# A change to a kernel

A Trainium2 kernel in raw Bass. Each change is traced through the code before it is run; then its result is given, and at the end why.

## The inputs

From the reference program:

~~~python
D_MODEL = 1024
BATCH = 1
SEQ = 512
DEPTH = 2
GRID_W = 64
CTX_LEN = 256
N_EVEN = (DEPTH + 1) // 2
N_ODD = DEPTH // 2
NORM_EPS = 1e-6
N_MOD = 6
SSD_WIDTH = D_MODEL
SSD_HEAD_DIM = 64
SSD_HEADS = SSD_WIDTH // SSD_HEAD_DIM
SSD_STATE = 128
SSD_GROUPS = 2
SSD_CONV = 3
SSD_CHUNK = 128
SSD_XBC = SSD_WIDTH + 2 * SSD_GROUPS * SSD_STATE
DT_PROJ_SCALE = 0.1
HY_WIDTH = D_MODEL
HY_SHORT = 3
HY_BANDS = 16
HY_EMB = 1 + 2 * HY_BANDS
HY_FFN = 64
HY_FAST_DECAY = 0.3
HY_SLOW_DECAY = 1.5
HY_DECAY_TARGET = 1e-2
COL_XBC = SSD_WIDTH
COL_DT = COL_XBC + SSD_XBC
COL_HY = COL_DT + 2 * SSD_HEADS
IN_COLS = COL_HY + 3 * HY_WIDTH
MIX_WIDTH = SSD_WIDTH + HY_WIDTH
ATTN_HEAD_DIM = 64
ATTN_Q_HEADS = 16
ATTN_KV_HEADS = 4
ATTN_GROUP = ATTN_Q_HEADS // ATTN_KV_HEADS
ATTN_Q_WIDTH = ATTN_Q_HEADS * ATTN_HEAD_DIM
ATTN_KV_WIDTH = ATTN_KV_HEADS * ATTN_HEAD_DIM
QKV_COLS = ATTN_Q_WIDTH + 2 * ATTN_KV_WIDTH
ATTN_SCALE = ATTN_HEAD_DIM ** -0.5
WINDOW = 128
ATTN_BLOCK = 128
~~~

The reference program's inputs, by name, type and shape:

~~~text
x: float32 [1, 512, 1024]
c: float32 [1, 1024]
ctx: float32 [1, 256, 1024]
c_ctx: float32 [1024]
ada_w: float32 [2, 1024, 6144]
ada_b: float32 [2, 6144]
norm1_g: float32 [2, 1024]
norm2_g: float32 [2, 1024]
hy_in_w: float32 [1, 1024, 5664]
ssd_conv_w: float32 [1, 3, 1536]
ssd_conv_b: float32 [1, 1536]
ssd_dt_bias: float32 [1, 2, 16]
ssd_a_log: float32 [1, 2, 16]
ssd_d: float32 [1, 16]
ssd_norm_g: float32 [1, 1024]
hy_conv_w: float32 [1, 3, 3072]
hy_conv_b: float32 [1, 3072]
hy_w1: float32 [1, 33, 64]
hy_b1: float32 [1, 64]
hy_w2: float32 [1, 64, 64]
hy_b2: float32 [1, 64]
hy_w3: float32 [1, 64, 64]
hy_b3: float32 [1, 64]
hy_w4: float32 [1, 64, 2048]
hy_freq: float32 [1, 3, 64]
hy_bias: float32 [1, 1024]
hy_out_w: float32 [1, 2048, 1024]
attn_qkv_w: float32 [1, 1024, 1536]
attn_sinks: float32 [1, 16]
attn_out_w: float32 [1, 1024, 1024]
ffn_w_in: float32 [2, 1024, 5632]
ffn_w_out: float32 [2, 2816, 1024]
final_g: float32 [1024]
~~~

## The kernel

This version passes the check below. Parts that the changes do not touch are left out, as marked.

~~~python
import concourse.bass as bass
import numpy as np
from concourse import mybir
from contextlib import ExitStack
D = 1024
LAT, CTX = 512, 256
TOK = LAT + CTX
P = 128
KT = D // P
HEADS, HD, GROUPS, STATE = 16, 64, 2, 128
XBC_BLKS = (D + 2 * GROUPS * STATE) // P
HY_FFN, HY_BANDS = 64, 16
# ... lines 13 to 18 left out
EPS = 1e-6
# ... lines 20 to 28 left out
SEGS = ((0, LAT), (LAT, TOK))
# ... lines 30 to 36 left out
VEC_W = _at
IDENT, ONES, KGTJ, KLTJ, LE, GE, ROT, MLEFT, MRIGHT = range(9)
# ... lines 39 to 51 left out
    for layer in range(2):
# ... lines 53 to 59 left out
JOBS, AT = weight_jobs()
# ... lines 61 to 64 left out
    for kind, layer, _ in JOBS:
# ... lines 66 to 80 left out
G0 = AT["out0"]
# ... lines 82 to 93 left out
class Count:
    def __init__(self, eng, sem):
        self.eng, self.sem, self.n, self.i, self.per = eng, sem, 0, None, 0
# ... lines 97 to 102 left out
    def link(self, ins):
        self.eng.wait_ge(self.sem, self.inc(ins))
# ... lines 105 to 112 left out
def build_kernel(nc, A, out):
# ... lines 114 to 119 left out
    with ctx:
        def sb(name, shape):
            return ctx.enter_context(nc.sbuf_tensor(name, shape, f32))
        def sem(name):
            return ctx.enter_context(nc.semaphore(name))
        x_at = -(-nc.sbuf_base // 32) * 32
        Xt = sb("residual", [P, KT * TOK])
        X = Xt[:, :].rearrange("p (k t) -> p k t", k=KT)
        hn_at = -(-nc.sbuf_base // 32) * 32
        HNt = sb("normed", [P, KT * TOK])
        w_at = -(-nc.sbuf_base // 32) * 32
        W = sb("weights", [P, SLOTS, JT, P])
        C = sb("consts", [P, 9, P])
        V = sb("vectors", [P, VEC_W])
        MOD = sb("mods", [P, 2, 48, 2])
        GA = sb("gains", [P, 4, KT, 2])
        CS = sb("silu_c", [P, KT, 2])
        Tt = sb("temps", [P, 4 * TOK])
        r_at = -(-nc.sbuf_base // 32) * 32
        R = sb("phase", [P, 29184])
# ... lines 140 to 142 left out
        SPU = sb("softplus_tmp", [P, 2, 192])
# ... lines 144 to 147 left out
        WDH, WDL = part("w_dt_hi", spu_at, 0, KT, 32), part("w_dt_lo", wd_at, 0, KT, 32)
        HNH0 = part("normed_first_hi", x_at, 0, KT, TOK)
# ... lines 150 to 152 left out
        HNL = part("normed_lo", hn_at, 0, KT, TOK)
# ... lines 154 to 157 left out
        HN = HNt[:, :].rearrange("p (k t) -> p k t", k=KT)
        T = Tt[:, :].rearrange("p (k t) -> p k t", k=4)
        def region(at, *dims):
            n = 1
            for d in dims:
                n *= d
            names = "abcd"[:len(dims)]
            ap = R[:, at:at + n]
            if len(dims) == 1:
                return ap
            return ap.rearrange(f"p ({' '.join(names)}) -> p {' '.join(names)}",
                                **{names[i]: dims[i] for i in range(1, len(dims))})
        def inside(base, at, *dims):
            n = 1
            for d in dims:
                n *= d
            names = "abcd"[:len(dims)]
            ap = base[:, at:at + n]
            if len(dims) == 1:
                return ap
            return ap.rearrange(f"p ({' '.join(names)}) -> p {' '.join(names)}",
                                **{names[i]: dims[i] for i in range(1, len(dims))})
        KS = region(0, 2, 6, D)
        UT = region(12288, 6, KT, P)
# ... lines 182 to 184 left out
        SD = region(17408, 2, 6, 512)
        W4 = region(23552, 2 * D)
        HF = inside(Xt, 0, 3, TOK)
        WIN = inside(HNt, 0, 6, 512)
        INV = inside(HNt, 3072, 2, 512)
# ... lines 190 to 195 stand in the diff
        ZT = inside(Xt, 2560, TOK)
        Z = region(0, KT, TOK)
        XBC = region(18432, XBC_BLKS, TOK)
        XT_ = region(6144, 6, KT, P)
        BT = region(27648, 6, 2, P)
        QT = region(0, KT, LAT)
# ... lines 202 to 208 left out
        AST = region(14336, 256)
# ... lines 210 to 216 left out
        BST = [inside(HNt, 5120, 4, P), spare[:, 1024:1536].rearrange("p (a b) -> p a b", a=4)]
        CBM = inside(HNt, 5632, 2, 2, P)
        HST = inside(Tt, 0, 2, 1024)
        DTS = inside(Tt, 2048, 1024)
        DTP = DTS[:, 0:192].rearrange("p (t h) -> p t h", t=6)
# ... lines 222 to 234 stand in the diff
        def dvec(name, base, i, step=1):
            at = i * step + (_cols[name] + base)
            return V[:, bass.ds(at, 1)] if not isinstance(at, int) else V[:, at:at + 1]
        w_loaded = [[sem(f"w_loaded{s}{b}") for b in range(2)] for s in range(SLOTS)]
        w_hi, w_lo = sem("weights_hi_ready"), sem("weights_lo_ready")
        blocks_done = sem("blocks_done")
        pair_free = [sem(f"pair_free{u}") for u in range(3)]
        a_ch, v_ch, g_ch = sem("act_order"), sem("dve_order"), sem("pool_order")
        x_in, c_in, v_in, small_in, t3_in, t4_in, win_in, rope_in = (
            sem(n) for n in ("x_in", "c_in", "v_in", "small_in", "t3_in", "t4_in", "win_in", "rope_in"))
        silu_c, mods_a, mods_b = sem("silu_c_ready"), sem("mods_a_ready"), sem("mods_b_ready")
        gains_ready = sem("gains_ready")
        names = """filter_bias filter_mm filter_arg filter_reduced filter_sin
# ... lines 248 to 250 left out
            x_stored xt_mm xt_copied dt_mm dt_abs dt_exp dt_ready dec_mm dec_ready dx_ready states_zero
            step_at step_seg step_exp step_mc step_y step_cb step_cbm step_xdt step_xde step_st step_added
            step_state step_b yz_ready yn_ready
# ... lines 254 to 260 stand in the diff
         u_ready, tp_mm, tp_copied, u_mm, u_prod, p_ready, inv_mm, g_ready,
         xs_ready, xt_mm, xt_copied, dt_mm, dta_raw, sp_exp, dt_a, dec_mm, dec_ready, dx_ready, st_zero,
         s_at, s_seg, s_exp, s_mc, s_y, s_cb, s_cbm, s_xdt, s_xde, s_st, s_yadd,
         s_stf, s_bst, yz_ready, yn_ready,
# ... lines 265 to 271 stand in the diff
            eng.wait_ge(pair_free[PLAN[gs[0]][b][0]], along([PLAN[g][b][1] + 1 for g in gs], i))
        def loops(eng, n, body, chain=None, per=0):
# ... lines 274 to 304 left out
        def _(sp):
            def load(gs, i, old):
                s = gs[0] % SLOTS
                for b in range(2):
                    if old == "steps":
                        sp.wait_ge(s_y, 4 * STEPS)
                    if old in ("product", "steps"):
                        sp.wait_ge(blocks_done, along([2 * (g - SLOTS) + 1 + b for g in gs], i))
# ... lines 313 to 316 left out
            def run(first, end, old):
                full = (end - first) // SLOTS
                def turn(i):
                    for r in range(SLOTS):
                        load([first + n * SLOTS + r for n in range(full)], i, old)
                loops(sp, full, turn)
                for g in range(first + full * SLOTS, end):
                    load([g], 0, old)
# ... lines 325 to 335 left out
        def _(pe):
            mm = pe.matmul
# ... lines 338 to 347 left out
            def tiles(gs, acc, b, n, rhs, segs, first, last, by_tile=None):
# ... lines 349 to 374 left out
            def ada(gs, i):
                for part in range(2):
                    jobs = [g + part for g in gs]
                    s = jobs[0] % SLOTS
                    for b in range(2):
                        half_ready(jobs, i, b)
                        if part == b == 0 and not (len(gs) == 1 and PAIR[gs[0]] == 0):
                            pe.wait_ge(row_copied, along([PAIR[g] for g in gs], i))
# ... lines 383 to 386 left out
                        ins.then_inc(blocks_done, 1)
            def flips(gs, i):
                pe.wait_ge(row_copied, along([PAIR[g] + 1 for g in gs], i))
                row = ROWS[PAIR[gs[-1]] >= 8]
                for q in range(4):
                    col = along([4 * JOBS[g][2] + 2 * q + 96 * JOBS[g][1] for g in gs], i)
                    dst = PS[:, 7, bass.ds(col, 2)] if not isinstance(col, int) else PS[:, 7, col:col + 2]
                    ins = mm(dst, row[0:2, q * P:q * P + P], C[0:2, IDENT, 0:2], start=True, stop=True)
                ins.then_inc(flipped, 1)
            hn = lambda k: (HNH0[:, k, :], HNL[:, k, :])
            def norm_sums(segs=SEGS):
                for k in range(KT):
                    pe.wait_ge(sq_ready, k + 1)
                    for a, b in segs:
# ... lines 401 to 410 stand in the diff
            rows = []
            def fill():
                if rows:
                    flips([rows.pop()], 0)
                if early:
                    rows.append(early.pop(0))
                    ada([rows[0]], 0)
            pe.wait_ge(small_in, 16 * 6)
            for layer in range(3):
                if layer:
                    pe.wait_ge(mlp_sin, layer)
                for a, b in SEGS:
                    if layer == 0:
                        ins = mm(PSF[0:64, a:b], W1S[0:HY_EMB, :], ZT[0:HY_EMB, a:b], start=True, stop=True)
                    else:
# ... lines 426 to 431 stand in the diff
                for t in range(6):
                    n = 6 * c + t
# ... lines 434 to 437 left out
                    for j in range(2):
                        ins = mm(PS[:, 2 * (n % 2) + j, :], HF[0:64, 2, t * P:t * P + P],
                                 W4[0:64, D * j + 512 * c:D * j + 512 * c + 512], start=True, stop=True)
                    ins.then_inc(kg_mm, 1)
                    if t % 2:
# ... lines 443 to 452 stand in the diff
                    L = LAT if lat else CTX
# ... lines 454 to 491 left out
            for c in range(2):
                for f in range(6):
# ... lines 494 to 496 left out
                    if n < 2:
                        pe.wait_ge(pair_free[n % 2], uses(n % 2, AT["x0"]))
# ... lines 499 to 528 left out
            def z_turn(i):
                gs = [AT["z"] + 3 * n for n in range(4)]
                two_blocks(gs, i, hn, between=lambda: flips([g - 2 for g in gs], i))
# ... lines 532 to 537 stand in the diff
                    pe.wait_ge(xs_ready, blk + 1)
                    if blk:
                        pe.wait_ge(xt_copied, blk)
                    for t in range(6):
                        ins = pe.transpose(TP[:, t * P:t * P + P], XBC[:, blk, t * P:t * P + P], C[:, IDENT, :])
                    ins.then_inc(xt_mm, 1)
# ... lines 544 to 565 stand in the diff
            pe.wait_ge(xt_copied, 10)
            for u in range(2):
                pe.wait_ge(pair_free[u], uses(u, AT["out0"]))
# ... lines 569 to 578 left out
            def segs(s, d, b):
# ... lines 580 to 583 left out
                mm(PS[:, 2 * r + 1, :], C[:, ONES, :], AT2[:, r, :], start=True, stop=True).then_inc(s_seg, 1)
            def heads(s, d, b):
# ... lines 586 to 592 left out
                for h in range(4 * b, 4 * b + 4):
                    hh = h - 4 * b
                    acc = PSF[64 * (h % 2):64 * (h % 2) + 64, 3072 + P * (h // 2):3072 + P * (h // 2) + P]
# ... lines 596 to 666 left out
            for t in range(6):
                acc = PSF[:, 2048 + 256 * t:2048 + 256 * t + 256] if t < 4 else PS[:, 7, 256 * (t - 4):256 * (t - 3)]
# ... lines 669 to 683 left out
            def attend(i, first):
                pe.wait_ge(at_q, i + 1)
                def scores(n):
                    b, h = divmod(n, 4)
                    lo, hi = max(b - 1, 0) * P, min(b + 2, 4) * P
# ... lines 689 to 745 left out
            pe.wait_ge(at_otlo, 16)
# ... lines 747 to 751 left out
        def _(act):
# ... lines 753 to 757 left out
            act.dma_start(V[:, 0:VEC_W - 2], A["vec"]).then_inc(v_in, 16)
# ... lines 759 to 764 left out
            act.dma_start(C[:, :, :], A["const"].rearrange("p (a b) -> p a b", a=9)).then_inc(c_in, 16)
            act.dma_start(WIN[:, :, :], A["window"][:, 0, :, :]).then_inc(win_in, 16)
            act.dma_start(BB[:, :], A["hy_bias"][0:1, 0:512].broadcast_to([P, 512])).then_inc(bias_in, 16)
            act.dma_start(C3[:, :, :], A["tab3"].rearrange("p (a b) -> p a b", a=2)).then_inc(t3_in, 16)
            act.dma_start(WD[:, :, :], A["w_dt"]).then_inc(wdt_in, 16)
# ... lines 770 to 773 left out
            def copy_row(gs, i):
                act.wait_ge(blocks_done, along([2 * g + 4 for g in gs], i))
                first = len(gs) == 1 and PAIR[gs[0]] == 0
                if not first:
                    act.wait_ge(flipped, along([PAIR[g] for g in gs], i))
                run(ROWS[PAIR[gs[-1]] >= 8][0:2, :], PS[0:2, 6, :], ACT.Copy).then_inc(row_copied, 1)
            for layer in range(3):
                act.wait_ge(mlp_mm, layer + 1)
                act.wait_ge(fb_ready, 1)
                run(HF[0:64, layer, :], PSF[0:64, 0:TOK], Id, scale=FBV[0:64, layer:layer + 1],
# ... lines 784 to 790 stand in the diff
                    act.wait_ge(kg_sd, n + 1)
                    if n:
                        act.wait_ge(ssq_added, n)
                    run(SQ2[:, :, :], SD[:, :, t, :], ACT.Square).then_inc(kg_sq, 1)
# ... lines 795 to 820 stand in the diff
                if wait:
                    wait()
                u = PLAN[gs[0]][b][0]
                apart()
                run(T[:, tbuf, :], pair(u), Id, scale=blk(wname), bias=blk(bname)).then_inc(cv_act, 1)
# ... lines 826 to 838 left out
            def copy_u(i):
                act.wait_ge(tp_mm, i + 1)
                apart()
                dst = UT[:, :, bass.ds(i, 1) if not isinstance(i, int) else slice(i, i + 1), :]
                run(dst, TP.rearrange("p (t a c) -> p t a c", t=6, a=1), ACT.Copy).then_inc(tp_copied, 1)
# ... lines 844 to 863 left out
            def z_turn(i):
                gs = [AT["z"] + 3 * n for n in range(4)]
                copy_row([g - 2 for g in gs], i)
                for b in range(2):
                    act.wait_ge(blocks_done, along([2 * g + 1 + b for g in gs], i))
                    apart()
                    blk = i * 2 + b
                    dst = Z[:, blk, :] if isinstance(blk, int) else \
                        Z[:, bass.ds(blk, 1), :].rearrange("p a b -> p (a b)")
                    run(dst, pair(b), ACT.Silu).then_inc(pair_free[b], 1)
            loops(act, 4, z_turn)
            def copy_x(blk):
                act.wait_ge(xt_mm, blk + 1)
                if blk < 8:
                    dst = XT_[:, :, blk, :]
                else:
# ... lines 880 to 885 stand in the diff
                    blk = 2 * n + b
                    def free():
                        if blk < 2:
                            act.wait_ge(g_ready, 8)
                    if blk >= 2:
                        act.wait_ge(xs_ready, blk - 1)
                    conv_first([g], 0, b, "scw", "scb", lambda nm: dvec(nm, (12 if nm == "scw" else 0), blk), b, free)
                for b in range(2):
                    blk = 2 * n + b
# ... lines 895 to 912 stand in the diff
                    apart()
                run(BST[d][:, 0:2, :], XBC[:, 8:10, bass.ds(t * P, P)], ACT.Copy)
                run(BST[d][:, 2:4, :], BT[:, bass.ds(t, 1), :, :].rearrange("p a b c -> p (a b) c"),
                    ACT.Copy).then_inc(s_bst, 1)
            def turn(s0, chunks, last):
                for d in range(2):
                    s = s0 + d
                    for b in range(4):
                        if b == 3 and not (last and d == 1):
                            place_b(s + 1, 1 - d, chunks[d + 2])
                        act.wait_ge(s_seg, s * 4 + (b + 1))
                        if not (isinstance(s, int) and s == 0 and b < 2):
# ... lines 925 to 930 stand in the diff
                act.wait_ge(yz_ready, k + 1)
                if k >= 2:
                    act.wait_ge(sq_mm, k - 1)
                run(T[:, k % 2, :], XBC[:, k, :], ACT.Square).then_inc(sq_ready, 1)
# ... lines 935 to 941 stand in the diff
                act.wait_ge(n_mul, KT + k + 1)
# ... lines 943 to 949 stand in the diff
                    name = f"up{layer}{half}"
                    done = FH * (2 * layer + half)
                    def up(gs, i, r):
                        act.wait_ge(blocks_done, along([2 * g + 1 for g in gs], i))
                        act.wait_ge(pair_free[1], along([PLAN[g][1][1] for g in gs], i))
                        run(T[:, 0, lo:hi], pair(0)[:, lo:hi], ACT.Silu).then_inc(pair_free[0], 1)
                        read(gs, i, 1, act)
                        apart()
                        run(at_row(HIDH, r)[:, lo:hi], T[:, 1, lo:hi], ACT.Copy).then_inc(hid_hi, 1)
# ... lines 959 to 965 stand in the diff
                w = LAT if n < 4 else TOK
                for b in range(2):
                    m = 2 * n + b
                    act.wait_ge(blocks_done, 2 * g + 1 + b)
                    if m >= 2:
                        act.wait_ge(q_done, m - 1)
                    run(T[:, b, 0:w], pair(b)[:, 0:w], ACT.Copy).then_inc(pair_free[b], 1)
            g = AT["qkv"] + 5
            act.wait_ge(blocks_done, 2 * g + 2)
            run(VT[:, 0:4, :], PSF[:, 2048:3072].rearrange("p (t c) -> p t c", t=4), ACT.Copy).then_inc(v_done, 1)
            act.wait_ge(blocks_done, 2 * g + 2)
            run(VT[:, 4:6, :], PS[:, 7, :].rearrange("p (t c) -> p t c", t=2), ACT.Copy).then_inc(v_done, 1)
            def attend(i, first):
# ... lines 979 to 985 left out
                run(AST[:, 200:204], V[:, bass.ds(at, 4)], ACT.Copy).then_inc(at_group, 1)
# ... lines 987 to 989 left out
                run(QG[:, :, :], src, ACT.Copy).then_inc(at_q, 1)
                act.wait_ge(at_group, i + 1)
                def probs(n):
# ... lines 993 to 1001 left out
                    run(PR[:, r, 0:w], PSF[:, 1024 * r + c0:1024 * r + 768], ACT.Exp, scale=ATTN_SCALE,
                        bias=AST[:, 32 + n:33 + n], accum_out=AST[:, 96 + n:97 + n]).then_inc(at_exp, 1)
                def out_copy(b):
                    act.wait_ge(at_ot, i * 4 + (b + 1))
                    apart()
                    run(OTH[:, bass.ds(i * 2, 2), b * P:b * P + P],
                        PS[:, 7, 0:256].rearrange("p (a c) -> p a c", a=2), ACT.Copy).then_inc(at_othi, 1)
# ... lines 1009 to 1015 left out
            with act.Fori(1, KV) as i:
# ... lines 1017 to 1023 stand in the diff
            TS, TT, STT = dve.tensor_scalar, dve.tensor_tensor, dve.scalar_tensor_tensor
# ... lines 1025 to 1039 left out
            def mods(layer, lo, hi):
                ab = V[:, _cols["ada_b"] + 48 * layer + lo:_cols["ada_b"] + 48 * layer + hi]
                return TT(MOD[:, layer, lo:hi, :], MODP[:, layer, lo:hi, :],
                          ab.unsqueeze(2).broadcast_to([P, hi - lo, 2]), ALU.add)
# ... lines 1044 to 1052 stand in the diff
                    n = 6 * c + t
                    if t == 0:
# ... lines 1055 to 1057 left out
                    dve.wait_ge(kg_mm, n + 1)
# ... lines 1059 to 1062 left out
                    if t in (0, 4):
                        ch.link(dve.memset(hb[0:1, :], 0.0))
                    TT(SD[:, 0, t, :], hf, hb, ALU.add)
                    TT(SD[:, 1, t, :], hf, hb, ALU.subtract).then_inc(kg_sd, 1)
# ... lines 1067 to 1073 stand in the diff
                        n = 12 * c + 2 * f + j
                        dst = KS[:, j, f, 512 * c:512 * c + 512]
                        dve.wait_ge(kd_mm, n + 1)
                        ins = TT(dst, PS[:, n % 4, :], inv, ALU.mult)
                        if j == 0:
# ... lines 1079 to 1100 stand in the diff
                    for j, (a, b) in enumerate(segs):
                        ins = TS(HN[:, k, a:b], HN[:, k, a:b], GA[:, which, k, j:j + 1],
                                 MOD[:, layer, 8 * shift + k, j:j + 1], ALU.mult, ALU.add)
# ... lines 1104 to 1109 left out
            def next_high(gs, i, b):
                if gs[-1] + 1 < len(JOBS):
                    dve.wait_ge(blocks_done, along([2 * g + 1 + b for g in gs], i))
                    split_high([SPLIT[NTH[g] + 1] for g in gs], i, b)
            dve.wait_ge(wdt_in, 16)
            dve.tensor_copy(WDH[:, :, :], WD[:, :, :]).then_inc(wdt_hi, 1)
# ... lines 1116 to 1118 left out
            dve.wait_ge(flipped, 8)
# ... lines 1120 to 1125 left out
            def conv(gs, i, b, wname, n, blk, count):
                dve.wait_ge(cv_act, count)
                p, t = pair(PLAN[gs[0]][b][0]), T[:, b, :]
                w0, w2 = blk(wname, 0), blk(wname, 2 * n)
                for w, shift in ((w0, -1), (w2, 1)):
                    for j, (lo, hi) in enumerate(SEGS):
                        a, e = (lo + 1, hi) if shift < 0 else (lo, hi - 1)
                        ins = STT(t[:, a:e], p[:, a + shift:e + shift], w, t[:, a:e], ALU.mult, ALU.add)
                    if shift < 0:
                        ch.link(ins)
                ins.then_inc(pair_free[PLAN[gs[0]][b][0]], 1)
# ... lines 1137 to 1156 left out
            for n in range(4):
# ... lines 1158 to 1162 left out
                for b in range(2):
                    j = 2 * n + b
                    dve.wait_ge(inv_mm, j + 1)
                    STT(G[:, j, 0:LAT], TP[:, 0:LAT], 1.0 / LAT, T[:, b, 0:LAT], ALU.mult, ALU.mult)
                    STT(G[:, j, LAT:TOK], TP[:, LAT:TOK], 1.0 / CTX, T[:, b, LAT:TOK], ALU.mult, ALU.mult) \
                        .then_inc(g_ready, 1)
            def z_turn(i):
# ... lines 1170 to 1190 stand in the diff
            s2, r = DTS[:, 0:192], DTS[:, 192:384]
            ch.link(TS(r, e, 2.0, None, ALU.add))
            ch.link(dve.reciprocal(r, r))
            ch.link(TT(e, e, r, ALU.mult))
            ch.link(TT(s2, e, e, ALU.mult))
            ch.link(TS(q, s2, 1.0 / 17, None, ALU.mult))
            for m in range(7, 0, -1):
                ch.link(STT(q, q, 1.0 / (2 * m + 1), s2, ALU.add, ALU.mult))
            ch.link(STT(q, q, 1.0, e, ALU.add, ALU.mult))
            ch.link(TS(raw, raw, 0.0, None, ALU.max))
# ... lines 1201 to 1206 stand in the diff
            dve.wait_ge(dx_ready, KT)
            def at(ap3, t):
                return ap3[:, bass.ds(t, 1), :].rearrange("p a b -> p (a b)")
            DECF = DEC[:, 0:96].rearrange("p (t h) -> p t h", t=6)
# ... lines 1211 to 1220 left out
            def mask_cb(s, d):
# ... lines 1222 to 1224 left out
                TT(CBM[:, d, :, :], PS[:, 5, 0:256].rearrange("p (g c) -> p g c", g=2),
                   C[:, LE if d == 0 else GE, :].unsqueeze(1).broadcast_to([P, 2, P]), ALU.mult).then_inc(s_cbm, 1)
            def weigh(s, d, t, b):
# ... lines 1228 to 1235 left out
                TT(e3, e3, ct.broadcast_to([P, 4, P]), ALU.mult).then_inc(s_mc, 1)
            def add_y(s, t, half):
                dve.wait_ge(s_y, s * 4 + (2 * half + 2))
                xs = XBC[:, 4 * half:4 * half + 4, bass.ds(t * P, P)]
                TT(xs, xs, PS[:, 6 + half, :].rearrange("p (k c) -> p k c", k=4), ALU.add).then_inc(s_yadd, 1)
# ... lines 1241 to 1287 left out
            def res(name, layer, m, segs, squares=True):
                two = name == "out1"
                lo, hi = segs[0][0], segs[-1][1]
# ... lines 1291 to 1320 left out
            def feed_forward(layer, n, segs):
                norm(n + 1, 2 * layer + 1, layer, 3, segs)
                lo, hi = segs[0][0], segs[-1][1]
# ... lines 1324 to 1343 left out
            for m in range(10):
# ... lines 1345 to 1354 left out
                dst = QT[:, m, :] if m < 8 else T[:, b, 0:LAT]
# ... lines 1356 to 1416 left out
        def _(pool):
            TT = pool.tensor_tensor
            pool.memset(vec("eps", 0), EPS).then_inc(eps_ready, 1)
            def add_ssq(c):
                for t in range(6):
                    n = 6 * c + t
                    pool.wait_ge(kg_sq, n + 1)
                    acc = SSA[:, t >= 4, :]
                    if t in (0, 4):
                        if c and t == 0:
                            pool.wait_ge(kg_ssq, 1)
                        TT(acc, SQ2[:, 0, :], SQ2[:, 1, :], ALU.add).then_inc(ssq_added, 1)
                        continue
                    pool.wait_ge(ssq_added, n)
                    TT(acc, acc, SQ2[:, 0, :], ALU.add).then_inc(g_ch, 1)
                    pool.wait_ge(g_ch, n - (c * 2 + (1 if t < 4 else 2)) + 1 - 0)
                    TT(acc, acc, SQ2[:, 1, :], ALU.add).then_inc(ssq_added, 1)
            add_ssq(0)
            pool.wait_ge(kg_free, 6)
            pool.dma_start(WIN[:, :, :], A["window"][:, 1, :, :]).then_inc(win2_in, 16)
# ... lines 1437 to 1442 stand in the diff
                    at = slice(HALF * b, HALF * b + width(gs[0], b))
                    pool.wait_ge(w_hi, along([2 * NTH[g] + b + 1 for g in gs], i))
# ... lines 1445 to 1450 left out
            def low_parts(n, segs=SEGS, high=HNH):
                lo, hi = segs[0][0], segs[-1][1]
                for k in range(KT):
                    pool.wait_ge(hn_hi, KT * n + k + 1)
                    TT(HNL[:, k, lo:hi], HN[:, k, lo:hi], high[:, k, lo:hi].bitcast(f32), ALU.subtract) \
                        .then_inc(hn_ready, 1)
            pool.wait_ge(wdt_hi, 1)
            TT(WDL[:, :, :], WD[:, :, :], WDH[:, :, :].bitcast(f32), ALU.subtract).then_inc(wdt_lo, 1)
            low([AT["uv"]], 0)
            low_parts(0, high=HNH0)
            def product(i, first):
# ... lines 1462 to 1466 left out
                TT(T[:, 2, :], T[:, 0, :], T[:, 1, :], ALU.mult).then_inc(u_ready, 1)
# ... lines 1468 to 1471 left out
            for c in range(2):
                for f in range(6):
# ... lines 1474 to 1477 left out
                    TT(ks, Tt[:, 1024:1536], Tt[:, 1536:2048], ALU.add).then_inc(p_ready, 1)
# ... lines 1479 to 1585 left out
def _layout(a):
    def tiles(w, cols):
# ... lines 1588 to 1591 left out
    for g, (kind, layer, n) in enumerate(JOBS):
# ... lines 1593 to 1627 left out
    vec = np.zeros((P, VEC_W - 2), np.float32)
# ... lines 1629 to 1666 left out
~~~

## The check

Each version is built for the chip and then run in the instruction-level simulator with its race detector on. The run must end, and the outputs must be finite and agree with the reference within bounds. A version can fail by a data race, a semaphore race, a deadlock, NaN or inf, wrong values, a read of memory that it has not written, or a refusal by the build. The simulator fills memory that was never written with NaN and refuses most reads of bytes that still belong to an earlier tile.

## Change 1, to the kernel above

~~~diff
--- before.py
+++ after.py
@@ -190,6 +190,7 @@
         BB = inside(HNt, 4096, 512)
         SQ2 = inside(HNt, 4608, 2, 512)
         SSA = Tt[:, 1024:2048].rearrange("p (a c) -> p a c", a=2)
+        KR = [inside(Xt, 5120, 16), inside(Xt, 5136, 16)]
         W1S = inside(Xt, 2304, 64)
         WS = inside(Xt, 2368, 2, 64)
         FBV = inside(Xt, 2496, 9)
@@ -222,13 +223,15 @@
         DTA = DTS[:, 192:384].rearrange("p (t h) -> p t h", t=6)
         DEC = DTS[:, 384:768]
         SPT = DTS[:, 768:960]
-        ROWS = [inside(HNt, 5632, 512), inside(Tt, 2304, 512)]
+        ROWS = [inside(HNt, 5632, 512), region(23552, 512)]
         PS = ctx.enter_context(nc.psum_tensor("psum", [P, 8, 512], f32))
         PSF = PS[:, :, :].rearrange("p b c -> p (b c)")
         def pair(u):
             return PSF[:, 1024 * u:1024 * u + TOK]
         TP = PSF[:, 2048:2048 + TOK]
         NP = PSF[:, 3072:3072 + TOK]
+        NS = PS[:, 7, 256:268]
+        RS = [T[:, 2, 0:12], T[:, 2, 16:28]]
         MODP = PS[:, 7, 0:192].rearrange("p (l b c) -> p l b c", l=2, b=48)
         def vec(name, n, w=1):
             return V[:, _cols[name] + n:_cols[name] + n + w]
@@ -254,7 +257,7 @@
             q_rot q_done k_done v_done
             at_q at_s at_neg at_sink at_exp at_pt at_ptc at_pv at_o at_ot at_otc
             fin_ready out_done eps_ready win2_in bias2_in at_group
-            wdt_in wdt_hi wdt_lo row_copied flipped sums_ready norm_summed hn_hi hid_hi hid_ready ssq_added mixed_hi mixed_lo at_othi at_otlo"""
+            n_rec n_spread kg_rec kg_spread inv_ready sq_order wdt_in wdt_hi wdt_lo row_copied flipped sums_ready norm_summed hn_hi hid_hi hid_ready ssq_added mixed_hi mixed_lo at_othi at_otlo"""
         (fb_ready, mlp_mm, mlp_arg, mlp_red, mlp_sin,
          kg_mm, kg_free, kg_sd, kg_sq, kg_ssq, kg_root, kg_ord, kd_mm, kd_ev, bias_in,
          sq_ready, sq_mm, n_sqrt, n_mul, hn_ready, cv_act,
@@ -265,7 +268,7 @@
          q_rot, q_done, k_done, v_done,
          at_q, at_s, at_neg, at_sinkexp, at_exp, at_pt, at_ptc, at_pv, at_o, at_ot, at_otc,
          fin_ready, out_done, eps_ready, win2_in, bias2_in, at_group,
-         wdt_in, wdt_hi, wdt_lo, row_copied, flipped, sums_ready, n_summed, hn_hi, hid_hi, hid_ready, ssq_added, mix_hi, mix_lo, at_othi, at_otlo) = (sem(n) for n in names.split())
+         n_rec, n_spread, kg_rec, kg_spread, inv_ready, sq_order, wdt_in, wdt_hi, wdt_lo, row_copied, flipped, sums_ready, n_summed, hn_hi, hid_hi, hid_ready, ssq_added, mix_hi, mix_lo, at_othi, at_otlo) = (sem(n) for n in names.split())
         def at_row(ap, k):
             return ap[:, bass.ds(k, 1), :].rearrange("p a b -> p (a b)")
         def read(gs, i, b, eng):
@@ -401,10 +404,17 @@
                         ins = mm(NP[:, a:b], C[:, ONES, :], T[:, k % 2, a:b], start=k == 0, stop=k == KT - 1)
                     ins.then_inc(sq_mm, 1)
             def norm_sum(n, segs=SEGS):
+                tiles = segs[-1][1] // P
                 pe.wait_ge(sums_ready, n + 1)
-                for a, b in segs:
-                    ins = mm(NP[:, a:b], C[:, ONES, :], T[:, 3, a:b], start=True, stop=True)
+                for t in range(tiles):
+                    ins = mm(NS[:, 2 * t:2 * t + 2], T[:, 3, t * P:t * P + P], C[:, ONES, 0:2],
+                             start=True, stop=True)
                 ins.then_inc(n_summed, 1)
+                pe.wait_ge(n_rec, n + 1)
+                for t in range(tiles):
+                    ins = mm(NP[:, t * P:t * P + P], RS[1][:, 2 * t:2 * t + 1].broadcast_to([P, P]),
+                             C[:, IDENT, :], start=True, stop=True)
+                ins.then_inc(n_spread, 1)
             pe.wait_ge(c_in, 16)
             pe.wait_ge(silu_c, 1)
             early = list(range(AT["ada_a"], AT["uv"], 2))
@@ -426,6 +436,7 @@
                         ins = mm(PSF[0:64, a:b], WS[0:64, layer - 1, :], HF[0:64, layer - 1, a:b],
                                  start=True, stop=True)
                 ins.then_inc(mlp_mm, 1)
+                fill()
             pe.wait_ge(mlp_sin, 3)
             pe.wait_ge(t3_in, 16)
             for c in range(2):
@@ -443,10 +454,16 @@
                         fill()
                 pe.wait_ge(ssq_added, 6 * (c + 1))
                 if c:
-                    pe.wait_ge(kg_root, 1)
-                for j in range(2):
-                    ins = mm(PS[:, 4 + j, :], C[:, ONES, :], SSA[:, j, :], start=True, stop=True)
+                    pe.wait_ge(inv_ready, 1)
+                for q in range(8):
+                    ins = mm(PS[:, 4, 2 * q:2 * q + 2], SSA[:, q // 4, P * (q % 4):P * (q % 4) + P],
+                             C[:, ONES, 0:2], start=True, stop=True)
                 ins.then_inc(kg_ssq, 1)
+                pe.wait_ge(kg_rec, c + 1)
+                for q in range(8):
+                    ins = mm(PSF[:, 2048 + P * q:2048 + P * q + P],
+                             KR[1][:, 2 * q:2 * q + 1].broadcast_to([P, P]), C[:, IDENT, :], start=True, stop=True)
+                ins.then_inc(kg_spread, 1)
                 for f in range(6):
                     lat = f < 4
                     ts = range(4) if lat else range(4, 6)
@@ -532,6 +549,15 @@
                 ada([g + 1 for g in gs], i)
             loops(pe, 4, z_turn)
             pe.wait_ge(g_ready, 8)
+            pe.wait_ge(wdt_lo, 1)
+            for t in range(6):
+                acc = PS[:, 4, 32 * t:32 * t + 32]
+                for k in range(KT):
+                    h, l = HNH0[:, k, t * P:t * P + P], HNL[:, k, t * P:t * P + P]
+                    mm(acc, h, WDH[:, k, :], start=k == 0, stop=False)
+                    mm(acc, h, WDL[:, k, :], start=False, stop=False)
+                    ins = mm(acc, l, WDH[:, k, :], start=False, stop=k == KT - 1)
+            ins.then_inc(dt_mm, 1)
             def transposes_x(n):
                 for b in range(2):
                     blk = 2 * n + b
@@ -544,22 +570,16 @@
             for n in range(6):
                 two_blocks([AT["xbc"] + n], 0, hn,
                            between=None if n else lambda: flips([AT["xbc"] - 2], 0))
+                if n == 1:
+                    pe.wait_ge(dta_raw, 1)
                 if n:
                     transposes_x(n - 1)
-            pe.wait_ge(wdt_lo, 1)
-            for t in range(6):
-                acc = PS[:, 6, 32 * t:32 * t + 32]
-                for k in range(KT):
-                    h, l = HNH0[:, k, t * P:t * P + P], HNL[:, k, t * P:t * P + P]
-                    mm(acc, h, WDH[:, k, :], start=k == 0, stop=False)
-                    mm(acc, h, WDL[:, k, :], start=False, stop=False)
-                    ins = mm(acc, l, WDH[:, k, :], start=False, stop=k == KT - 1)
-            ins.then_inc(dt_mm, 1)
-            pe.wait_ge(dt_a, 1)
-            for d in range(2):
-                mm(PS[:, 6, 192 * 0 + 96 * d:96 * d + 96].rearrange("p (t h) -> p t h", t=6),
-                   C[:, KGTJ if d == 0 else KLTJ, :], DTA[:, :, 16 * d:16 * d + 16], start=True, stop=True)
-            mm(PS[:, 6, 192:384], C[:, ONES, :], DTS[:, 192:384], start=True, stop=True).then_inc(dec_mm, 1)
+                if n == 2:
+                    pe.wait_ge(dt_a, 1)
+                    for d in range(2):
+                        mm(PS[:, 6, 192 * 0 + 96 * d:96 * d + 96].rearrange("p (t h) -> p t h", t=6),
+                           C[:, KGTJ if d == 0 else KLTJ, :], DTA[:, :, 16 * d:16 * d + 16], start=True, stop=True)
+                    mm(PS[:, 6, 192:384], C[:, ONES, :], DTS[:, 192:384], start=True, stop=True).then_inc(dec_mm, 1)
             pe.wait_ge(xs_ready, 12)
             pe.wait_ge(dec_ready, 1)
             pe.wait_ge(mods_b, 1)
@@ -784,7 +804,8 @@
                     bias=FBV[0:64, 6 + layer:7 + layer]).then_inc(mlp_arg, 1)
                 act.wait_ge(mlp_red, layer + 1)
                 run(HF[0:64, layer, :], HF[0:64, layer, :], ACT.Sin).then_inc(mlp_sin, 1)
-            early = 0
+                copy_row([AT["ada_a"] + 2 * layer], 0)
+            early = 3
             for c in range(2):
                 for t in range(6):
                     n = 6 * c + t
@@ -795,26 +816,26 @@
                     if t % 2 and early < 8:
                         copy_row([AT["ada_a"] + 2 * early], 0)
                         early += 1
+                act.wait_ge(kg_ssq, c + 1)
+                run(KR[0], PS[:, 4, 0:16], ACT.Sqrt, scale=0.5, bias=vec("eps", 0)).then_inc(kg_root, 1)
+                act.wait_ge(kg_spread, c + 1)
                 if c:
-                    act.wait_ge(kg_mm, 12)
                     act.dma_start(X[:, :, :], A["xT"]).then_inc(x_in, 16)
-                act.wait_ge(kg_ssq, c + 1)
-                if c:
                     act.wait_ge(kd_ev, 12)
-                run(INV[:, :, :], PS[:, 4:6, :], ACT.Sqrt, scale=0.5, bias=vec("eps", 0)).then_inc(kg_root, 1)
-                while early < 6 * (c + 1) and early < 8:
+                run(INV[:, :, :], PS[:, 4:6, :], ACT.Copy).then_inc(inv_ready, 1)
+                while early < 8:
                     copy_row([AT["ada_a"] + 2 * early], 0)
                     early += 1
-            def root(n, segs=SEGS):
-                lo, hi = segs[0][0], segs[-1][1]
-                run(T[:, 2, lo:hi], NP[:, lo:hi], ACT.Sqrt, scale=1.0 / D, bias=vec("eps", 0)).then_inc(n_sqrt, 1)
+            def root(segs=SEGS):
+                n = 2 * segs[-1][1] // P
+                run(RS[0][:, 0:n], NS[:, 0:n], ACT.Sqrt, scale=1.0 / D, bias=vec("eps", 0)).then_inc(n_sqrt, 1)
             def high_parts(muls, segs=SEGS, high=HNH):
                 lo, hi = segs[0][0], segs[-1][1]
                 for k in range(KT):
                     act.wait_ge(n_mul, muls + k + 1)
                     run(high[:, k, lo:hi], HN[:, k, lo:hi], ACT.Copy).then_inc(hn_hi, 1)
             act.wait_ge(n_summed, 1)
-            root(0)
+            root()
             high_parts(0, high=HNH0)
             def conv_first(gs, i, b, wname, bname, blk, tbuf, wait=None):
                 act.wait_ge(blocks_done, along([2 * g + 1 + b for g in gs], i))
@@ -880,6 +901,9 @@
                     dst = BT[:, :, blk - 8, :]
                 run(dst, TP.rearrange("p (t c) -> p t c", t=6), ACT.Copy).then_inc(xt_copied, 1)
             copy_row([AT["xbc"] - 2], 0)
+            act.wait_ge(dta_raw, 1)
+            run(SPU[:, 1, :], SPU[:, 0, :], ACT.Exp, scale=-1.0).then_inc(sp_exp, 1)
+            run(vec("alog", 0, 32), vec("alog", 0, 32), ACT.Exp).then_inc(sp_exp, 1)
             for n in range(6):
                 g = AT["xbc"] + n
                 for b in range(2):
@@ -895,18 +919,15 @@
                     read([g], 0, b, act)
                     run(XBC[:, blk, :], T[:, b, :], ACT.Silu).then_inc(xs_ready, 1)
                 if n:
-                    copy_x(2 * n - 2)
-                    copy_x(2 * n - 1)
-            act.wait_ge(dt_mm, 1)
+                    for k in (2 * n - 2, 2 * n - 1):
+                        copy_x(k)
+                        if k < KT:
+                            run(XBC[:, k, :], XBC[:, k, :], ACT.Copy, scale=vec("dskip", k)).then_inc(dx_ready, 1)
+                if n == 3:
+                    act.wait_ge(dec_mm, 1)
+                    run(DEC, PS[:, 6, 0:384], ACT.Exp).then_inc(dec_ready, 1)
+            act.wait_ge(blocks_done, 2 * G0)
             act.dma_start(X[:, :, :], A["xT"]).then_inc(x_in, 16)
-            act.wait_ge(dta_raw, 1)
-            run(SPU[:, 1, :], SPU[:, 0, :], ACT.Exp, scale=-1.0).then_inc(sp_exp, 1)
-            run(vec("alog", 0, 32), vec("alog", 0, 32), ACT.Exp).then_inc(sp_exp, 1)
-            act.wait_ge(dec_mm, 1)
-            run(DEC, PS[:, 6, 0:384], ACT.Exp).then_inc(dec_ready, 1)
-            for k in range(KT):
-                act.wait_ge(xt_mm, 10)
-                run(XBC[:, k, :], XBC[:, k, :], ACT.Copy, scale=vec("dskip", k)).then_inc(dx_ready, 1)
             def place_b(s, d, t):
                 if not (isinstance(s, int) and s < 2):
                     act.wait_ge(s_st, s * 2 - 2)
@@ -925,6 +946,8 @@
                             act.wait_ge(s_y, s * 4 + (b - 1))
                         r = b % 2
                         run(LEB[:, r, :], PSF[:, 1024 * r:1024 * r + 1024], ACT.Exp).then_inc(s_exp, 1)
+            act.wait_ge(xt_copied, 10)
+            act.wait_ge(xs_ready, XBC_BLKS)
             place_b(0, 0, 4)
             chunk_turns(act, turn)
             for k in range(KT):
@@ -935,7 +958,7 @@
                 if k < 4:
                     run(YGH[:, 1, k, :], G[:, k, :], ACT.Copy).then_inc(mix_hi, 1)
             act.wait_ge(sq_mm, KT)
-            root(1)
+            run(T[:, 2, :], NP, ACT.Sqrt, scale=1.0 / D, bias=vec("eps", 0)).then_inc(n_sqrt, 1)
             for k in range(4, KT):
                 run(YGH[:, 1, k, :], G[:, k, :], ACT.Copy).then_inc(mix_hi, 1)
             for k in range(KT):
@@ -943,7 +966,7 @@
                 run(YGH[:, 0, k, :], XBC[:, k, :], ACT.Copy).then_inc(mix_hi, 1)
             def feed_forward(layer, n, segs):
                 act.wait_ge(n_summed, n + 1)
-                root(n + 1, segs)
+                root(segs)
                 high_parts(KT * (n + 1), segs)
                 lo, hi = segs[0][0], segs[-1][1]
                 for half in range(2):
@@ -959,7 +982,7 @@
                     job_turns(act, name, FH, up, peel=1)
             feed_forward(0, 1, SEGS)
             act.wait_ge(n_summed, 3)
-            root(3)
+            root()
             high_parts(3 * KT)
             for n in range(5):
                 g = AT["qkv"] + n
@@ -1017,7 +1040,7 @@
                 attend(i, False)
             feed_forward(1, 3, (SEGS[0],))
             act.wait_ge(n_summed, 5)
-            root(5, (SEGS[0],))
+            root((SEGS[0],))
         @block.vector
         def _(dve):
             ch = Count(dve, v_ch)
@@ -1044,9 +1067,9 @@
             def gains(which, layer, m, name):
                 g = vec(name, 8 * layer, 8).unsqueeze(2).broadcast_to([P, KT, 2])
                 return STT(GA[:, which, :, :], MOD[:, layer, 8 * m:8 * m + 8, :], 1.0, g, ALU.add, ALU.mult)
-            def add_squares(x, lo, hi, tmp=2):
-                ch.link(TT(T[:, tmp, lo:hi], x[:, lo:hi], x[:, lo:hi], ALU.mult))
-                return TT(T[:, 3, lo:hi], T[:, 3, lo:hi], T[:, tmp, lo:hi], ALU.add)
+            def add_squares(x, lo, hi):
+                ch.link(TT(T[:, 2, lo:hi], x[:, lo:hi], x[:, lo:hi], ALU.mult))
+                return TT(T[:, 3, lo:hi], T[:, 3, lo:hi], T[:, 2, lo:hi], ALU.add)
             hf, hb = Tt[:, 0:512], Tt[:, 512:1024]
             for c in range(2):
                 for t in range(6):
@@ -1067,7 +1090,8 @@
                     dve.wait_ge(kg_sd, n + 1)
                 dve.wait_ge(kg_root, c + 1)
                 dve.wait_ge(bias2_in if c else bias_in, 16)
-                ch.link(dve.reciprocal(INV[:, :, :], INV[:, :, :]))
+                dve.reciprocal(KR[1], KR[0]).then_inc(kg_rec, 1)
+                dve.wait_ge(inv_ready, c + 1)
                 for f in range(6):
                     inv = INV[:, f >= 4, :]
                     for j in range(2):
@@ -1079,22 +1103,14 @@
                             ch.link(ins)
                             ins = TT(dst, dst, BB[:, :], ALU.add)
                         ins.then_inc(kd_ev, 1)
-                    if c and f == 1:
-                        dve.wait_ge(x_in, 16)
-                        ch.link(dve.memset(T[:, 3, :], 0.0))
-                    if c and f >= 2:
-                        for k in (2 * f - 4, 2 * f - 3):
-                            ins = add_squares(X[:, k, :], 0, TOK, 0)
-                            if k < KT - 1:
-                                ch.link(ins)
-                            else:
-                                ins.then_inc(sums_ready, 1)
             def norm(n, which=None, layer=0, shift=0, segs=SEGS, last=False):
                 lo, hi = segs[0][0], segs[-1][1]
                 dve.wait_ge(n_sqrt, n + 1)
-                ch.link(dve.reciprocal(T[:, 3, lo:hi], T[:, 2, lo:hi]))
+                c = 2 * hi // P
+                dve.reciprocal(RS[1][:, 0:c], RS[0][:, 0:c]).then_inc(n_rec, 1)
+                dve.wait_ge(n_spread, n + 1 if n == 0 else n)
                 for k in range(KT):
-                    ch.link(TT(HN[:, k, lo:hi], X[:, k, lo:hi], T[:, 3, lo:hi], ALU.mult))
+                    ch.link(TT(HN[:, k, lo:hi], X[:, k, lo:hi], NP[:, lo:hi], ALU.mult))
                     if last:
                         TS(HN[:, k, lo:hi], HN[:, k, lo:hi], vec("fin", k), None, ALU.mult).then_inc(fin_ready, 1)
                         continue
@@ -1170,21 +1186,9 @@
                 for b in range(2):
                     next_high([AT["z"] + 3 * n for n in range(4)], i, b)
             loops(dve, 4, z_turn)
-            dve.wait_ge(flipped, 24)
-            mods(0, 16, 48)
-            mods(1, 16, 48).then_inc(mods_b, 1)
-            dve.wait_ge(mods_b, 1)
-            gains(1, 0, 4, "n2").then_inc(pair_free[2], 1)
-            gains(2, 1, 1, "n1")
-            gains(3, 1, 4, "n2").then_inc(gains_ready, 1)
-            for n in range(6):
-                for b in range(2):
-                    if n < 5:
-                        next_high([AT["xbc"] + n], 0, b)
-                    conv([AT["xbc"] + n], 0, b, "scw", 12, lambda nm, o: dvec(nm, o, 2 * n + b), 24 + 2 * n + b + 1)
             dve.wait_ge(dt_mm, 1)
             raw, e, q = SPT, SPU[:, 1, :], SPU[:, 0, :]
-            ch.link(TT(raw.rearrange("p (t h) -> p t h", t=6), PS[:, 6, 0:192].rearrange("p (t h) -> p t h", t=6),
+            ch.link(TT(raw.rearrange("p (t h) -> p t h", t=6), PS[:, 4, 0:192].rearrange("p (t h) -> p t h", t=6),
                        vec("dtb", 0, 32).unsqueeze(1).broadcast_to([P, 6, 32]), ALU.add))
             STT(q, raw, -1.0, raw, ALU.mult, ALU.max).then_inc(dta_raw, 1)
             dve.wait_ge(sp_exp, 2)
@@ -1201,6 +1205,18 @@
             ch.link(STT(DTS[:, 0:192], q, 2.0, raw, ALU.mult, ALU.add))
             STT(DTA[:, :, :], DTP[:, :, :], -1.0, vec("alog", 0, 32).unsqueeze(1).broadcast_to([P, 6, 32]),
                 ALU.mult, ALU.mult).then_inc(dt_a, 1)
+            dve.wait_ge(flipped, 24)
+            mods(0, 16, 48)
+            mods(1, 16, 48).then_inc(mods_b, 1)
+            dve.wait_ge(mods_b, 1)
+            gains(1, 0, 4, "n2").then_inc(pair_free[2], 1)
+            gains(2, 1, 1, "n1")
+            gains(3, 1, 4, "n2").then_inc(gains_ready, 1)
+            for n in range(6):
+                for b in range(2):
+                    if n < 5:
+                        next_high([AT["xbc"] + n], 0, b)
+                    conv([AT["xbc"] + n], 0, b, "scw", 12, lambda nm, o: dvec(nm, o, 2 * n + b), 24 + 2 * n + b + 1)
             dve.wait_ge(st_zero, 1)
             dve.wait_ge(dec_ready, 1)
             dve.wait_ge(xt_copied, 10)
@@ -1437,6 +1453,16 @@
             pool.wait_ge(kd_ev, 12)
             pool.dma_start(BB[:, :], A["hy_bias"][0:1, 512:1024].broadcast_to([P, 512])).then_inc(bias2_in, 16)
             add_ssq(1)
+            pool.wait_ge(x_in, 16)
+            pool.wait_ge(kg_sd, 12)
+            for k in range(KT):
+                dst = T[:, 0 if k else 3, :]
+                TT(dst, X[:, k, :], X[:, k, :], ALU.mult).then_inc(sq_order, 1)
+                pool.wait_ge(sq_order, max(2 * k, 1))
+                if k:
+                    TT(T[:, 3, :], T[:, 3, :], T[:, 0, :], ALU.add).then_inc(sq_order, 1)
+                    pool.wait_ge(sq_order, 2 * k + 1)
+            pool.memset(vec("eps", 1), EPS).then_inc(sums_ready, 1)
             def low(gs, i, halves=(0, 1)):
                 s = gs[0] % SLOTS
                 for b in halves:
~~~

### Trace

1. The hunks, in diff order.
- `KR`: Xt 5120:5152.
- `ROWS[1]` moves from Tt 2304 to region 23552:24064. `NS` is bank 7, columns 256:268. `RS` is two 12-column pieces of T row 2.
- Six new semaphores, added to both lists in the same place.
- `norm_sum`: column sums go to `NS`, then `n_rec` is awaited, then spread into `NP` (banks 6 and 7).
- `fill()` is called in each sine layer.
- The filter norm uses `KR`, bank 4, then a spread into banks 4 and 5.
- The dt matmuls move before xbc, from bank 6 to bank 4. The decay matmuls move to n == 2.
- ACT: row copies, root, softplus, the dskip scale, DEC and the X load all move.
- DVE: `INV` loses its reciprocal, squares leave for Pool, `norm` reads `NP`, and dt precedes the xbc convolutions.
- Pool: squares of X, and a memset of `vec("eps", 1)`.

2. Does the spread compute the right thing? The sum matmul takes T[:, 3, 128t:128t+128] as stationary and ones as moving, so row m of `NS` holds token 128t+m's sum, twice. The spread has stationary r[k] in every column against the identity, so out[m, n] = r[n]. `NP` thus holds each token's reciprocal on every partition. For 768 tokens there are 6 tiles and 12 columns; for `SEGS[0]`, 4 tiles and 8 columns, and `2 * hi // P` gives 12 and 8. The filter form has q = 0..7, `SSA[:, q // 4]`, output 2048+128q, so a = 0 lands in bank 4 and a = 1 in bank 5, as `INV` expects. The `norm` product has one PSUM input and one SBUF input, which the Trainium skill's PSUM page permits (at most one PSUM tensor input).

3. Do the norm counts match? `norm` runs with n = 0, 2, 3, 4, 5, since the gated norm takes `n_sqrt` 2. `norm_sum` runs with 0..4. `n_spread` waits are 1, 2, 3, 4, 5 by `n + 1 if n == 0 else n`; `n_rec` rises once per such norm, and PE waits n+1 = 1..5. They agree.

4. Are `RS` bytes safe? `RS[0]` is Tt 1536:1548, inside `SSA` half 1. ACT writes it after `n_summed`, which follows PE's last read of `SSA`. Later, `add_squares` writes T row 2 on DVE, and `sums_ready` then `n_summed` order that before the root. `RS[1]` is read by PE before `n_spread`, which DVE awaits. Closed by those waits.

5. `NP` is now read by DVE for all eight k. Can PE overwrite banks 6 and 7 meanwhile? For norm 0 the next writers are the ada jobs (bank 6) and flips (bank 7) after the first uv blocks. Those blocks need all hn parts, which come through `n_mul` k = 7, `hn_hi` and `hn_ready`, so DVE's reads of `NP` have ended. Up blocks use pairs 0 and 1, banks 0 to 3. The call sites of `norm_sum(0)` and its guard against `mods` reading bank 7 are left out; the old form already wrote `NP` columns 512:768 over bank 7 columns 0:256, which include `MODP`, so an ordering there was already needed for correct values.

6. Filter phase, c = 0 then 1. PE writes bank 4 columns 0:16 and raises `kg_ssq` 1; ACT roots into `KR[0]`, `kg_root` 1; DVE raises `kg_rec` 1; PE spreads, `kg_spread` 1; ACT copies to `INV`, `inv_ready` 1. At c = 1 PE waits `inv_ready` 1 before touching bank 4, and ACT waits `kd_ev` 12 before overwriting `INV`. `KR[0]` is rewritten after ACT has passed `kg_spread` 1. No bank is read while written.

7. X is loaded over Xt, which holds HF, ZT and `KR`. ACT issues the DMA after `kg_spread` 2; PE has by then finished the twelfth `kg_mm` and both reads of `KR[1]`, and DVE's read of `KR[0]` precedes `kg_rec` 2. The dropped wait `kg_mm` 12 is implied.

8. Pool squares: k = 0 raises `sq_order` to 1 and waits max(0, 1) = 1. k = 1: 2, wait 2, add, 3, wait 3. k = 7: 14, wait 14, then 15, wait 15. The memset carrying `sums_ready` follows that wait, so it is a real completion signal. T row 0 overlaps `hf`/`hb`; `kg_sd` 12 closes DVE's use. T row 3 starts at 2304, past `SSA`'s end 2048. Is `eps` two columns wide? The table is left out; V's DMA stops at `VEC_W - 2`, so two trailing columns exist that it does not load.

9. Row fills. PE issues three in the sine layers, three at t = 1, 3, 5 of c = 0, with the remainder at later fills. ACT copies three, then three, then `while early < 8` at c = 0. Pairs 6 and 7 need PE to proceed. If their fills come only at c = 1, t = 1 and 3, PE's kernel matmuls there need DVE's `kg_sd` in the printed waits, and not ACT's squares. The old bound `6 * (c + 1)` with three printed fills implies further fills in the f loop. No cycle shows.

10. `ROWS[1]` lies over W4 23552:25600, whose last read is `kg_mm` 12, long before pair 8. It lies over XBC blocks 6 and 7 (23040:24576). Those are written at n = 3, after PE's last flips at n = 0. SD ends at exactly 23552. Its move is needed because DTS (Tt 2048:3072) is now filled before that last flip.

11. dt moves. Bank 4 is TP; PE has passed `g_ready` 8, so DVE's TP reads are over. DVE reads bank 4 and raises `dta_raw`; PE waits it at n == 1 before the first transpose. SPU shares bytes with WDH, and DVE writes SPU only after `dt_mm`. DTS lies beyond T rows 0 and 1 (0:1536), which the convolutions use. Bank 6 at n == 2: the last ada row was copied before its flips at n = 0.

12. Deadlock there? PE ends z and dt without needing xbc work. DVE waits `dt_mm`, then `sp_exp` 2; ACT copies row xbc-2, waits `dta_raw`, and gives both. DVE then waits `flipped` 24, raised in PE's n = 0, whose weights were split in `z_turn`. PE n = 2 waits `dt_a`, already given; ACT n = 3 waits `dec_mm` from PE n = 2. This runs through.

13. The dskip scale writes XBC[k] in place right after `copy_x(k)`, which awaited `xt_mm` k+1, so the transposes have read it; `dx_ready` reaches 8. The X reload waits `blocks_done` 2*G0, past the last HNH0 and HNL read, including dt by PE order. `place_b` writes HNt after that.

14. The riskiest new access is DVE's reading of `NP` in banks 6 and 7 across the norm. It is closed by the hn chain that holds PE's next blocks. Hidden call sites leave some doubt, but no printed line leads to a failure; the version is expected to pass.

Verdict before the run: it passes the check (chance of passing: 77 in 100).

### Result

The version passed the check.

## Why change 1 passed

A near version failed with a data race:

~~~text
RaceCondition: Single-core race (core 0)
READ(phase) without proper synchronization with prior op WRITE(phase) which is Activation instruction #155, but this READ is only synchronized with Activation instructions through #154.
Prior Instruction I-8930 : ACT Activation wait:S[xt_mm]>=10 out=[dt.float32@phase_set+27776:[[29184, 128], [256, 6], [1, 128]]] in=[dt.float32@psum_set+2048:[[4096, 128], [1, 768]], 0, 1, 0] func=ActivationFunctionType.Copy  update:S[xt_copied]++1
Current Instruction I-8934 : ACT Activation out=[dt.float32@normed_set+5376:[[6144, 128], [1, 256]]] in=[dt.float32@phase_set+28672:[[29184, 128], [1, 256]], 0, 1, 0] func=ActivationFunctionType.Copy  update:S[step_b]++1
~~~

From that version to this one:

~~~diff
--- before.py
+++ after.py
@@ -947,4 +947,6 @@
                         r = b % 2
                         run(LEB[:, r, :], PSF[:, 1024 * r:1024 * r + 1024], ACT.Exp).then_inc(s_exp, 1)
+            act.wait_ge(xt_copied, 10)
+            act.wait_ge(xs_ready, XBC_BLKS)
             place_b(0, 0, 4)
             chunk_turns(act, turn)
~~~

The place most easily broken is `place_b(0, 0, 4)`. Its second copy reads `BT` on ACT soon after ACT's own `copy_x(9)` wrote part of it. `act.wait_ge(xt_copied, 10)` keeps this right, because it holds ACT until the tenth copy has completed.

The near version lacks that wait. Its message names the pair: the write at phase+27776 is `BT` (27648) plus 128, the stripe of block 9, raising `xt_copied`. The read at phase+28672 is `BT` at t = 4, copied to `BST[0][:, 2:4, :]` at 5120 + 256 = 5376. The message says the read is synchronised only through #154, while the write is #155. The rule comes from the message: program order on ACT does not order a read after a write.

Before the change, a chain protected the read: ACT issued `sp_exp` after the last copy, DVE turned it into `dt_a`, PE into `dec_mm`, and ACT waited `dec_mm`. Change 1 moves all of that ahead of the last copies.

The added `xs_ready` wait is not what the message needed: the read of `XBC[:, 8:10]` already followed `xt_mm` 10, whose transposes waited `xs_ready` 10. A run with only one of the waits: not run.

On a chip. No chip run of this version is shown, and a pass in the simulator leaves that open.

The trace in hindsight. The forecast was right, but no step reached the deciding place. Step 1 omits both waits before `place_b(0, 0, 4)`, and step 13 treats only its write to HNt, not its read of `BT`.

Step 9 is false in "need DVE's `kg_sd` in the printed waits": no printed PE line waits `kg_sd`; the printed waits on it stand on ACT, DVE and Pool, and PE's own there are left out. Step 9 also guessed fills in the f loop; steps 5, 8 and 11 leaned on left-out lines for call sites, the vector table and `spu_at`.

The pass settles for the simulator the doubts over `NP`, the width of `eps` and the row fills.

To carry over. When a change moves work out from between a write and a read on one ScalarE queue, check whether the moved waits were what ordered the pair. Then look for a wait on the writer's own semaphore before the read.
